# Hybrid layer: gated recurrence heads, windowed attention, gated feed-forward, normalisations

A Trainium2 kernel in Tile, and a series of changes to it. Each change is traced through the code, then its result is given.

The kernel processes 2048 tokens in two halves of 1024; each half runs a mixing phase and then the feed-forward phases `out_proj`, `gate_up` and `down`. Apart from the values that `project_v` makes for `hgrn`, the projections that `hgrn`, `attend` and `att_keys` use go through `unit`, which takes fp32 weights and activations split into high and low `F32R` parts and accumulates three TensorE products per block into two 512-column PSUM tiles. In the mixing phase four `hgrn` heads and four `attend` pairs are Python generators, and `ORDER` fixes the sequence in which their stages are issued. The units that open a half are computed before its stage loop, by the top-level code for the first half and at the end of `down` for the second, while `kcarry`, `vcarry` and `state` are allocated outside the loop over halves. Tile orders the engines by data dependences and by the slots of each pool tag.

## The inputs

The reference program's inputs, by name, type and shape:

~~~text
x: float32 [1, 2048, 1024]
norm_mix_w: float32 [1, 1024]
w_in: float32 [1, 1024, 2816]
b_attn: float32 [1, 768]
lb_logits: float32 [2, 512]
hg_norm_w: float32 [1, 128]
sinks: float32 [1, 8]
w_out: float32 [1, 1024, 1024]
norm_ffn_w: float32 [1, 1024]
w_gate: float32 [1, 1024, 2816]
w_up: float32 [1, 1024, 2816]
conv_w: float32 [1, 3, 2816]
conv_b: float32 [1, 2816]
w_down: float32 [1, 2816, 1024]
final_norm_w: float32 [1024]
~~~

## The kernel

This version passes the check below. Parts that the changes do not touch are left out, as marked.

~~~python
import math
from contextlib import ExitStack
import concourse.bass as bass
import concourse.tile as tile
from concourse import mybir
from concourse._compat import with_exitstack
F32 = mybir.dt.float32
F32R = mybir.dt.float32r
U32 = mybir.dt.uint32
I32 = mybir.dt.int32
AF = mybir.ActivationFunctionType
ALU = mybir.AluOpType
AX = mybir.AxisListType
PSUM = bass.MemoryType.PSUM
P = 128
D = 1024
KT = D // P
S = 2048
HALF = 1024
NH = S // HALF
TT = HALF // P
NB = HALF // 512
HG = 4
ATT_J = 4
HD = 64
FF = 2816
FT = FF // P
EPS = 1e-6
PIECES = [2, 2, 2, 2, 2, 1]
GA = 1152
OPS = ["B11", "T1", "B21", "T2", "T3", "B22", "T4"]
QUADS = ["A11", "A12", "A21", "A22"]
PRODUCTS = [("P1", "A11", "B11"), ("P5", "S1", "T1"), ("P6", "S2", "T2"), ("P3", "S4", "B22"),
            ("P7", "S3", "T3"), ("P2", "A12", "B21"), ("P4", "A22", "T4")]
AFTER = {2: 'po'}
UP_AFTER = 'T2'
ORDER = ("f0 q0 l0 k0 qa0 sc0 v0 v1 f1 pv0 pw0 q1 s0 p0 l1 qa1 sc1 f2 q2 s1 p1 pv1 pw1 vb0 l2 qa2 sc2 f3 q3 s2 p2 pv2 pw2 l3 qa3 sc3 s3 p3 pv3 pw3 g0 g1 m4 m5 m6 g2 m0 m1 g3 m7 m2 m3").split()
LEVELS = [1, 2, 4, 8, 16, 32, 64]
VISITS = [[[0], [1]], [[2, 4]], [[8, 16]], [[32, 64]]]
NEG = -1.0e30
UT = 7
RAW = 3
VB = 2
TURNED_PAIRS = 4
KV_HOME = "f"
V_HELD = 2
V_ORDER = (3, 2, 1, 0)
TURNED_HEADS = 4
@with_exitstack
def hymba_layer(ctx: ExitStack, tc: tile.TileContext, a: dict, out: bass.AP, rows_out: bass.AP):
    nc = tc.nc
    def pool(name, bufs=1, space=None, stack=ctx, **kw):
        if space is not None:
            kw["space"] = space
        return stack.enter_context(tc.tile_pool(name=name, bufs=bufs, **kw))
# ... lines 56 to 65 left out
    def ps(kind, name):
        return spaces[kind].tile([P, 512], F32, tag=kind, name=name)
    aux = ("hg", "at")
    def halves():
        return [(b, slice(b * 512, (b + 1) * 512)) for b in range(NB)]
    nmw = cp.tile([P, 16], F32, name="nmw")[:, 0:KT]
    nc.scalar.dma_start(nmw, a["norm_mix_w"])
    ident = cp.tile([P, P], F32, name="ident")
    state = cp.tile([P, HG, P], F32, name="state")
    warm = cp.tile([P, 32], F32, name="warm")[:, 0:1]
# ... lines 76 to 80 left out
    halo = cp.tile([P, FT, 2], F32, name="halo")
    nc.vector.memset(halo, 0.0)
    kc = dp.tile([P, 2, P], F32, name="kcarry")
    vc = dp.tile([P, P], F32, name="vcarry")
# ... lines 85 to 87 left out
    def constants():
        C.own = cp.tile([P, P], F32, name="own")
        C.ownT = cp.tile([P, P], F32, name="ownT")
        for t, op, sgn in ((C.own, ALU.is_ge, 1), (C.ownT, ALU.is_ge, -1)):
            nc.gpsimd.memset(t, 1.0)
            nc.gpsimd.affine_select(out=t, in_=t, compare_op=op, fill=0.0, base=0,
                                    pattern=[[-sgn, P]], channel_multiplier=sgn)
        C.lmask = {}
        for m in LEVELS[:5]:
            t = cp.tile([P, 2, 64], F32, name=f"lmask{m}")
            nb = 64 // m
            nc.gpsimd.memset(t, 1.0)
            for side in range(2):
                ts = t[:, side]
                nc.gpsimd.affine_select(out=ts, in_=ts, compare_op=ALU.is_ge, fill=0.0, base=-side * m,
                                        pattern=[[-2 * m, nb], [0, m]], channel_multiplier=1)
                nc.gpsimd.affine_select(out=ts, in_=ts, compare_op=ALU.is_ge, fill=0.0, base=m - 1 + side * m,
                                        pattern=[[2 * m, nb], [0, m]], channel_multiplier=-1)
            C.lmask[m] = t
        battn = C.battn = cp.tile([P, 6], F32, name="battn")
        nc.sync.dma_start(battn, a["b_attn"])
        C.bq = cp.tile([P, ATT_J], F32, name="bq")
        nc.vector.tensor_scalar(C.bq, battn[:, 0:ATT_J], 0.125, None, op0=ALU.mult)
        C.hgw = cp.tile([P, 1], F32, name="hgw")
        nc.sync.dma_start(C.hgw, a["hg_norm_w"])
        nc.vector.tensor_scalar(C.hgw, C.hgw, 0.5, None, op0=ALU.mult)
        C.sinkb = cp.tile([P, ATT_J, 2], F32, name="sinkb")
        nc.sync.dma_start(C.sinkb.rearrange("p j k -> p (j k)"), a["sinks"].to_broadcast([P, 8]))
        C.nfw = cp.tile([P, KT], F32, name="nfw")
        nc.sync.dma_start(C.nfw, a["norm_ffn_w"])
        C.fnw = cp.tile([P, KT], F32, name="fnw")
        nc.sync.dma_start(C.fnw, a["final_norm_w"])
        C.cw = cp.tile([P, FT, 4], F32, name="cw")
        nc.sync.dma_start(C.cw, a["conv"])
        lbl = cp.tile([P, 2, HG], F32, name="lbl")
        nc.sync.dma_start(lbl, a["lb_logits"])
        lbm = cp.tile([P, HG], F32, name="lbm")
        nc.vector.tensor_tensor(lbm, lbl[:, 0], lbl[:, 1], op=ALU.max)
        lbe = cp.tile([P, 2, HG], F32, name="lbe")
        nc.vector.tensor_tensor(lbe, lbl, lbm.unsqueeze(1).to_broadcast([P, 2, HG]), op=ALU.subtract)
        nc.scalar.activation(lbe, lbe, AF.Exp)
        nc.vector.tensor_tensor(lbm, lbe[:, 0], lbe[:, 1], op=ALU.add)
        nc.vector.reciprocal(lbm, lbm)
        C.lb = cp.tile([P, HG], F32, name="lb")
        nc.vector.tensor_tensor(C.lb, lbe[:, 0], lbm, op=ALU.mult)
        C.omlb = cp.tile([P, HG], F32, name="omlb")
        nc.vector.tensor_scalar(C.omlb, C.lb, -0.5, 0.5, op0=ALU.mult, op1=ALU.add)
        nc.vector.tensor_scalar(C.lb, C.lb, 0.5, 0.5, op0=ALU.mult, op1=ALU.add)
    made = []
    def sums(dst, acc):
        n = acc.shape[-1] // P
        for c0 in range(0, n, 4):
            k = min(4, n - c0)
            st = ps(aux[c0 // 4 % 2], "pst")
            for c in range(k):
                nc.tensor.transpose(st[:, c * P:(c + 1) * P], acc[:, (c0 + c) * P:(c0 + c + 1) * P], ident)
            nc.vector.tensor_reduce(dst[:, c0:c0 + k], st[:, 0:k * P].rearrange("p (c t) -> p c t", c=k),
                                    axis=AX.X, op=ALU.add)
    def rsqrt(ss, n, scale, keep=None):
        ms = sp.tile([P, n], F32, tag=f"ms{n}", name="ms")
# ... lines 148 to 151 left out
        y = sp.tile([P, n], F32, tag=f"y{n}{keep}", name="y")
# ... lines 153 to 156 left out
        t = sp.tile([P, n], F32, tag=f"t{n}", name="t")
# ... lines 158 to 162 left out
    def raw4(src):
        t = wp.tile([P, D], F32, tag="raw", name="raw", bufs=RAW)
        if src is not None:
            nc.sync.dma_start(t, src)
        return t
    def prep(src, slots=False, parts=(slice(0, D),)):
        raw = raw4(None)
        hi, lo = [hp.tile([P, D], F32R, tag="m", name=f"w{t}", bufs=KT) if slots else
                  wp.tile([P, D], F32R, tag=t, name=f"w{t}", bufs=2) for t in ("hi", "lo")]
        for c in parts:
            nc.sync.dma_start(raw[:, c], src[:, c])
            nc.scalar.copy(hi[:, c], raw[:, c])
            nc.vector.tensor_tensor(lo[:, c], raw[:, c], hi[:, c].bitcast(F32), op=ALU.subtract)
        return hi, lo
    def unit(src, X, name, order=range(KT), kind="mm", then={}, in_turn=False):
        hi, lo = src if isinstance(src, tuple) else prep(src)
        o = [ps(aux[b] if kind == "aux" else kind, f"{name}{b}") for b in range(NB)]
        order = list(order)
        for both in [[h] for h in halves()] if in_turn else [halves()]:
            for i, kt in enumerate(order):
                if i in then:
                    then[i]()
                wh, wl = hi[:, kt * P:(kt + 1) * P], lo[:, kt * P:(kt + 1) * P]
                xh, xl = X[kt]
                for w, x, f, l in ((wh, xh, kt == order[0], False), (wh, xl, False, False),
                                   (wl, xh, False, kt == order[-1])):
                    for b, bs in both:
                        nc.tensor.matmul(o[b], w, x[:, bs], start=f, stop=l)
        return o
    def new_x():
        return (xp.tile([P, HALF], F32R, tag="xh", name="XH", bufs=KT),
                xp.tile([P, HALF], F32R, tag="xl", name="XL", bufs=KT))
    def split(src, w=None, eng=None, dst=None):
        h, l = dst or new_x()
        if w is None:
            nc.scalar.copy(h, src)
            (eng or nc.vector).tensor_tensor(l, src, h.bitcast(F32), op=ALU.subtract)
        else:
            nc.scalar.activation(h, src, AF.Identity, scale=w)
            nc.vector.scalar_tensor_tensor(l, src, w, h.bitcast(F32), op0=ALU.mult, op1=ALU.subtract)
        return h, l
    class Stats:
        def __init__(self, acc, sq=None, eng=None, k=0):
            self.acc, self.sq, self.eng, self.k = acc, sq, eng or [nc.vector], k
        def halves(self):
            n = self.acc.shape[-1] // 2
            return [Stats(self.acc[:, i * n:(i + 1) * n], self.sq, self.eng, self.k) for i in range(2)]
        def add(self, src):
            t = self.acc if self.k == 0 else self.sq()[:, 0:src.shape[-1]] if self.sq else src
            nc.scalar.activation(t, src, AF.Square)
            if self.k:
                self.eng[self.k % len(self.eng)].tensor_tensor(self.acc, self.acc, t, op=ALU.add)
            self.k += 1
        def inverse(self, keep):
            n = self.acc.shape[-1]
            nt = n // P
            self.rs = rsqrt(self.acc, nt, 1.0 / D, keep)
            return made[-1]
        def spread(self, bank=None):
            n = self.acc.shape[-1]
            w = min(n, 512)
            for b in range(n // w):
                pb = ps(aux[b % 2 if bank is None else bank], "pinv")[:, 0:w]
                for c in range(w // P):
                    i = b * w // P + c
                    nc.tensor.transpose(pb[:, c * P:(c + 1) * P], self.rs[:, i:i + 1].to_broadcast([P, P]), ident)
                if bank is not None:
                    return pb
                nc.scalar.copy(self.acc[:, b * w:(b + 1) * w], pb)
    def inv_tile():
        return xp.tile([P, HALF], F32, tag="inv", name="invb", bufs=1)
    def slot(name):
        return hp.tile([P, HALF], F32, tag="m", name=name, bufs=KT)
    def load(hf, X, stage):
        st = Stats(inv_tile())
        for kt in range(KT):
            x = stage()
            X.append(new_x())
            nc.sync.dma_start(x, a["xP"][kt, :, hf * HALF:(hf + 1) * HALF])
            split(x, nmw[:, kt:kt + 1], dst=X[kt])
            st.add(x)
            yield st
    def load_first(X, W):
        st = Stats(inv_tile())
        wait, todo = [], {0: [(0, 0, 512)], 1: [(1, 0, 512)], 2: [(0, 512, D), (1, 512, D)]}
        raws = [raw4(None) for _ in range(2)]
        W += [[wp.tile([P, D], F32R, tag=t, name=f"w{t}", bufs=2) for t in ("hi", "lo")] for _ in range(2)]
        def weights(n):
            for u, c0, c1 in todo.pop(n, ()):
                c = slice(c0, c1)
                hi, lo = W[u]
                nc.sync.dma_start(raws[u][:, c], a[("w_f", "w_q")[u]][0][:, c])
                nc.scalar.copy(hi[:, c], raws[u][:, c])
                nc.vector.tensor_tensor(lo[:, c], raws[u][:, c], hi[:, c].bitcast(F32), op=ALU.subtract)
        weights(0)
        for kt in range(KT):
            x = slot("x")
            X.append(new_x())
            for c in [bs for _, bs in halves()] if kt == 0 else [slice(0, HALF)]:
                nc.sync.dma_start(x[:, c], a["xP"][kt, :, c])
                split(x[:, c], nmw[:, kt:kt + 1], dst=[t[:, c] for t in X[kt]])
            weights(kt + 1)
            wait.append(x)
            if kt >= 3:
                st.add(wait.pop(0))
        for x in wait:
            st.add(x)
        return st
    def first_unit(X, W, i, then={}, kind="mm"):
        return unit(tuple(W[i]) if W else a[("w_f", "w_q")[i]][0], X, ("f", "hq")[i], kind=kind, then=then)
    def blocks(t, turn=False):
        v = t.rearrange("p (g r) -> p g r", r=32)
        return v[:, :, ::-1] if turn else v
    def across(t, base, dims, r=slice(0, P)):
        v = t[r, :]
        return bass.AP(v.tensor, v.offset + base, [list(v.ap[0])] + dims)
    def turned(p, tag, bufs, src, dst):
        t = p.tile([P, 4, 8, 32], F32, tag=tag, name="turn", bufs=bufs)
        nc.vector.transpose(t, src.rearrange("p n (c j) -> p c n j", j=32))
        for a in range(4):
            for c in range(4):
                eng = nc.gpsimd if c % 2 else nc.sync
                eng.dma_start(dst[32 * c:32 * c + 32, a], t[32 * a:32 * a + 32, c])
    def rows(kv):
        return slice(kv * HD, (kv + 1) * HD)
    def att_keys(hf, kv, X, invb, p):
        KS = p.tile([P, 2, P + HALF], F32R, name="KS")
        V = p.tile([P, 1 + TT, P], F32, name="V")
        if hf:
            nc.sync.dma_start(KS.bitcast(F32)[:, :, 0:P], kc)
            nc.sync.dma_start(V[:, 0], vc)
        kT, vT = [p.tile([P, HALF], F32, tag=tag, name=n, bufs=2) for n, tag in (("kT", KV_HOME), ("vT", KV_HOME))]
        for jj, dst in ((ATT_J, kT), (ATT_J + 1, vT)):
            o = kv[jj - ATT_J] or unit(a["w_att"][jj], X, "kv")
            for b, bs in halves():
                nc.vector.tensor_tensor(blocks(dst[:, bs], b), blocks(o[b]), blocks(invb[:, bs]), op=ALU.mult)
                nc.scalar.activation(dst[:, bs], dst[:, bs], AF.Identity, bias=C.battn[:, jj:jj + 1])
        for kv in range(2):
            r, other = rows(kv), rows(1 - kv)
            nc.scalar.copy(KS[r, kv, P:], kT[r])
            nc.vector.tensor_tensor(KS[other, kv, P:], kT[r], KS[r, kv, P:].bitcast(F32), op=ALU.subtract)
        for b in range(NB):
            pv = ps("at", "pv")
            for i in range(4):
                t0 = (b * 4 + i) * P
                nc.tensor.transpose(pv[:, i * P:(i + 1) * P], vT[:, t0:t0 + P], ident)
            nc.scalar.copy(V[:, 1 + 4 * b:5 + 4 * b].rearrange("p a b -> p (a b)"), pv)
        if hf + 1 < NH:
            nc.sync.dma_start(kc, KS.bitcast(F32)[:, :, HALF:HALF + P])
            nc.sync.dma_start(vc, V[:, TT])
        VD = p.tile([P, TT, P], F32, name="VD")
        if hf:
            nc.vector.tensor_tensor(VD, V[:, 1:], V[:, 0:TT], op=ALU.subtract)
        else:
            nc.scalar.copy(VD[:, 0], V[:, 1])
            nc.vector.tensor_tensor(VD[:, 1:], V[:, 2:], V[:, 1:TT], op=ALU.subtract)
        return KS, V, VD
    def attend(hf, j, X, invb, keys, mix, p):
        o = unit(a["w_att"][j], X, "q")
        qT = slot(f"att{j}")
        for b, bs in halves():
            nc.vector.scalar_tensor_tensor(blocks(qT[:, bs], b), blocks(o[b]), 0.125, blocks(invb[:, bs]),
                                           op0=ALU.mult, op1=ALU.mult)
            nc.scalar.activation(qT[:, bs], qT[:, bs], AF.Identity, bias=C.bq[:, j:j + 1])
        yield
        KS, V, VD = keys
        scs = []
        for g in range(NB):
            sc = p.tile([P, 2, 4, P], F32, tag="sc", name="sc", bufs=2)
            gs = slice(g * 512, (g + 1) * 512)
            for kv in range(2):
                r, other = rows(kv), rows(1 - kv)
                qx = p.tile([P, 2, 512], F32R, tag="pp", name="qx", bufs=3)
                qh, ql = qx[:, 0], qx[:, 1]
                nc.scalar.copy(qh[r], qT[r, gs])
                nc.scalar.copy(qh[other], qT[r, gs])
                nc.vector.tensor_tensor(ql[r], qT[r, gs], qh[r].bitcast(F32), op=ALU.subtract)
                nc.scalar.copy(ql[other], ql[r].bitcast(F32))
                for i0 in (0, 2):
                    pb = ps("at", "psc")
                    first = hf == 0 and g == 0 and i0 == 0
                    for i in range(2):
# ... lines 345 to 348 left out
                        for t, qx in enumerate((qh, ql)):
                            nc.tensor.matmul(o, qx[:, (i0 + i) * P:(i0 + i + 1) * P], KS[:, kv, ks],
                                             start=t == 0, stop=t == 1)
                    pv = pb.rearrange("p (i w k) -> p i w k", i=2, w=2)
                    dst = sc[:, kv, i0:i0 + 2]
                    if first:
                        nc.vector.memset(dst[:, 0], NEG)
                        nc.scalar.copy(dst[:, 1], pv[:, 1, 0])
                    else:
                        nc.scalar.copy(dst, pv[:, :, 0])
                    nc.vector.copy_predicated(
                        dst, C.own.bitcast(U32).unsqueeze(1).to_broadcast([P, 2, P]), pv[:, :, 1])
            m = p.tile([P, 2, 4], F32, tag="mx", name="m", bufs=2)
# ... lines 362 to 365 left out
            es = p.tile([P, 2, 4], F32, tag="es", name="es", bufs=2)
            nc.vector.tensor_tensor(es, sk, m, op=ALU.subtract)
            nc.vector.tensor_scalar(m, m, -1.0, None, op0=ALU.mult)
            den = p.tile([P, 2, 4], F32, tag="den", name="den", bufs=2)
            for kv in range(2):
                for i in range(4):
                    nc.scalar.activation(sc[:, kv, i], sc[:, kv, i], AF.Exp, bias=m[:, kv, i:i + 1],
                                         accum_out=den[:, kv, i:i + 1])
            nc.scalar.activation(es, es, AF.Exp)
# ... lines 375 to 377 left out
            if j < TURNED_PAIRS:
                pt = p.tile([P, 4, 8, 32], F32, tag="sc", name="pt", bufs=2)
# ... lines 380 to 383 left out
        def values(g, n0, whole, own):
            oT = ps("at", "poT")
            for i in range(4):
                n = n0 + i
                noprev = hf == 0 and n == 0
                for w, (vv, pr) in enumerate(((VD, own), (V, whole))):
                    for kv in (1, 0) if not (w and noprev) else ():
                        r = rows(kv)
                        mm = nc.tensor.matmul(oT[r, i * P:(i + 1) * P], vv[:, n, r], pr[:, 4 * kv + i],
                                              start=w == 0, stop=noprev or w == 1)
            return mm, oT
        def done(g, oT):
            gs = slice(g * 512, (g + 1) * 512)
            if j < ATT_J - 1 or "m7" in ORDER:
                nc.scalar.copy(qT[:, gs], oT)
                mix[4 + j] = qT
            else:
                if g == 0:
                    mix[4 + j] = new_x()
                h, l = mix[4 + j]
                nc.scalar.copy(h[:, gs], oT)
                nc.vector.tensor_tensor(l[:, gs], oT, h[:, gs].bitcast(F32), op=ALU.subtract)
        mk = C.ownT.rearrange("p (a q) -> p a q", a=4).unsqueeze(1)
        if j < TURNED_PAIRS:
            both = []
            for sc in scs:
                own = p.tile([P, 8, 4, 32], F32, tag="pp", name="po", bufs=3)
                whole = sc.rearrange("p a n q -> p n a q")
                nc.vector.tensor_tensor(own, whole, mk.to_broadcast([P, 8, 4, 32]), op=ALU.mult)
                both.append((whole, own))
            last, oTs = None, {}
            for g in (1, 0):
# ... lines 416 to 422 left out
        for g, sc in enumerate(scs):
            own = p.tile([P, 8, 4, 32], F32, tag="pp", name="po", bufs=3)
            whole = p.tile([P, 8, 4, 32], F32, tag="pp", name="pw", bufs=3)
            for kv in range(2):
                pt = ps("at", "ppt")
                for i in range(4):
                    nc.tensor.transpose(pt[:, i * P:(i + 1) * P], sc[:, kv, i], ident)
                ptv = pt.rearrange("p (n a q) -> p n a q", n=4, a=4)
                bs = slice(4 * kv, 4 * kv + 4)
                nc.scalar.copy(whole[:, bs].rearrange("p n a q -> p (n a q)"), pt)
                nc.vector.tensor_tensor(own[:, bs], ptv, mk.to_broadcast([P, 4, 4, 32]), op=ALU.mult)
            done(g, values(g, g * 4, whole, own)[1])
            yield
    def hgrn(hf, h, X, invb, vs, WG, gates, mix, p, fu=None, qu=None, f=None):
        fu = fu or unit(a["w_f"][h], X, "f")
        f = f or p.tile([P, HALF], F32, tag="f", name="f", bufs=2)
        for b, bs in halves():
            nc.vector.tensor_tensor(f[:, bs], fu[b], invb[:, bs], op=ALU.mult)
            nc.scalar.activation(f[:, bs], f[:, bs], AF.Tanh, scale=0.5)
        yield
        qu = qu or unit(a["w_q"][h], X, "hq")
        q = slot(f"hg{h}")
        for b, bs in halves():
            nc.vector.scalar_tensor_tensor(q[:, bs], qu[b], 128.0 ** -0.5, invb[:, bs], op0=ALU.mult, op1=ALU.mult)
        nc.scalar.activation(f, f, AF.Identity, scale=C.omlb[:, h:h + 1], bias=C.lb[:, h:h + 1])
        yield
        K = p.tile([P, HALF], F32, tag="K", name="K", bufs=1)
        nc.scalar.activation(K, f, AF.Identity, scale=-1.0, bias=1.0)
        Q = p.tile([P, HALF], F32, tag="Q", name="Q", bufs=1)
        nc.vector.tensor_tensor(Q, q, f, op=ALU.mult)
        ST = (hp.tile([P, 2, TT, 64], F32, tag="m", name="ST", bufs=KT) if h < HG - 1 else
              p.tile([P, 2, TT, 64], F32, tag="t4", name="ST", bufs=2))
        nc.gpsimd.memset(ST[rows(1), 0], 0.0)
        Fs = {1: f}
        def sides(m):
            n, nu = 64 // m, TT // 2
            return ([[512 - m, 2], [P, nu], [2 * m, n], [1, m]], [[512 + m, 2], [P, nu], [2 * m, n], [1, m]])
        def gather(m):
            G = p.tile([P, 512], F32, tag="G", name="G", bufs=2)
            GQ = p.tile([P, 512], F32, tag="GQ", name="GQ", bufs=2)
            if m == 32:
                for t, src, w in ((G, K, 0), (GQ, Q, 1)):
                    nc.scalar.copy(t.rearrange("p (b m) -> p b m", m=m),
                                   src.rearrange("p (b w m) -> p b w m", w=2, m=m)[:, :, w])
                return G, GQ
            far, near = sides(m)
            nc.scalar.copy(across(G, 0, [[m, 2], [P, TT // 2], [2 * m, 64 // m], [1, m]]), across(K, 0, near))
            nc.scalar.copy(across(GQ, 0, [[256, 2], [64, TT // 2], [m, 64 // m], [1, m]]), across(Q, m, far))
            return G, GQ
        def decay(m):
# ... lines 473 to 487 left out
            Fn = p.tile([P, nb], F32, tag=f"F{m}", name=f"F{m}", bufs=1 + m // 64)[:, 0:nb]
            nc.vector.tensor_tensor(Fn, Fv[:, :, 0], Fv[:, :, 1], op=ALU.mult)
            Fs[2 * m] = Fn
        def scores(m, pl, at, parts):
# ... lines 492 to 496 left out
            elif m < 32:
                G, GQ = parts
# ... lines 499 to 503 left out
            elif m == 32:
                G, GQ = parts
# ... lines 506 to 538 left out
        def gate():
            gu = unit(WG.get(h, a["w_g"][h]), X, "g")
            s = p.tile([P, HALF], F32, tag="f", name="sg", bufs=2)
            t = p.tile([P, HALF], F32, tag="f", name="ug", bufs=2) if late else q
# ... lines 543 to 581 left out
        Kn = p.tile([P, TT, P], F32, tag="t4", name="Kn", bufs=2)
# ... lines 583 to 589 left out
        SS = p.tile([P, TT, P], F32, tag="SS", name="SS", bufs=1)
# ... lines 591 to 605 left out
        on = p.tile([P, TT, P], F32, tag="t4", name="on", bufs=2)
        ss = p.tile([P, TT], F32, tag="ss", name="ss", bufs=2)
# ... lines 608 to 648 left out
    def project_v(g, X, rs, p, V4):
        if g == 0:
            V4["v"] = [p.tile([P, TT, P], F32, tag="v", name="v", bufs=VB) for _ in range(2)]
            V4["w"] = {}
            V4["kept"] = dp.tile([2, P, TT, P], F32, name="vkept")
# ... lines 654 to 682 left out
    def values_back(V4, p):
        v = [p.tile([P, TT, P], F32, tag="v", name="v", bufs=VB) for _ in range(2)]
        for t, kept in zip(v, V4["kept"]):
            nc.sync.dma_start(t, kept)
        return v
    def split_into(h, l, src, eng=None):
        nc.scalar.copy(h, src)
        return (eng or nc.vector).tensor_tensor(l, src, h.bitcast(F32), op=ALU.subtract)
    class Operands:
        def __init__(self, p):
            self.p, self.t = p, {}
        def get(self, op, i):
            if (op, i // 2) not in self.t:
                if op in ("B11", "T1", "B21"):
                    pl, tags, n = self.p, ("xh2", "xl2"), 6
                else:
                    pl, tags, n = xp, ("xh", "xl"), KT
                self.t[op, i // 2] = [pl.tile([P, 2, 512], F32R, tag=t, name=op, bufs=n) for t in tags]
            h, l = self.t[op, i // 2]
            return h[:, i % 2], l[:, i % 2]
    def out_proj(hf, M, p):
# ... lines 704 to 707 left out
        sts = [Stats(acc[:, bs], lambda: p.tile([P, 512], F32, tag="ut", name="sq", bufs=UT)) for _, bs in halves()]
# ... lines 709 to 711 left out
        W = [prep(a["w_out"][d], d == 2) for d in range(3)]
        first = None
        for d in range(KT):
            t = slot(f"h{d}")
            nc.sync.dma_start(t, a["xT"][d, :, hf * HALF:(hf + 1) * HALF])
            if d == KT - 2:
                W += [prep(a["w_out"][k]) for k in (d, d + 1)]
                first = prep_pair(a["w_gate"][0], a["w_gate"][1],
                                  lambda n, shape=[P, D]: p.tile(shape, F32R, tag="dd" if n == "dd" else "ga", name=n,
                                                                 bufs=1 if n == "dd" else 2),
                                  lambda n: p.tile([P, 512], F32, tag="ut", name=n, bufs=UT))
# ... lines 723 to 728 left out
            k = dp.tile([P, HALF], F32, name=f"keep{hf}{d}")
            kept.append(k)
            u = v[d - 4] if d >= 4 else None
            w = [t[:, bs] if d < KT - 1 else p.tile([P, 512], F32, tag="ut", name="v7", bufs=UT) for _, bs in halves()]
# ... lines 733 to 740 left out
            if d < 4:
                split_into(*ops.get("B11", d), t[:, lo])
                t1 = p.tile([P, 512], F32, tag="ut", name="t1", bufs=UT)
# ... lines 744 to 754 left out
    def prep_pair(src1, src2, home=None, ut=None, raws=None):
        r1, r2 = raws or (raw4(src1), raw4(src2))
        lo, hi = slice(0, 512), slice(512, D)
        def ring():
            return (wp.tile([P, D], F32R, tag="hi", name="whi", bufs=2),
                    wp.tile([P, D], F32R, tag="lo", name="wlo", bufs=2))
        def m(name, shape=[P, D], dt=F32R):
            return hp.tile(shape, dt, tag="m", name=name, bufs=KT)
        A = None if home else ring()
# ... lines 764 to 767 left out
        else:
            S = m("S", [P, D], F32)
            S1, S2, S4 = S[:, lo], S[:, hi], r1[:, hi]
        B = Sh, Sl = [(home or m)(n) for n in ("Sh", "Sl")]
# ... lines 772 to 780 left out
        if not A:
            A = ring()
            split_into(*A, r1)
        R = ring()
# ... lines 785 to 790 left out
    def pair_unit(W, ops, p, evac, then={}, ahead=False):
        def prod(o, w, t, more=False):
            wh, wl = W[w]
            then.pop(w, lambda: None)()
            for i in range(4):
                xh, xl = ops.get(t, i)
                ws = slice(i * P, (i + 1) * P)
                nc.tensor.matmul(o, wh[:, ws], xh, start=i == 0 and not more, stop=False, skip_group_check=more)
                nc.tensor.matmul(o, wh[:, ws], xl, start=False, stop=False, skip_group_check=more)
                nc.tensor.matmul(o, wl[:, ws], xh, start=False, stop=i == 3, skip_group_check=more)
        def out(o, name):
            t = p.tile([P, 512], F32, tag="ut", name=name, bufs=UT)
            nc.scalar.copy(t, o)
            return t
        X = ps("mm", "X")
        prod(X, "A11", "B11")
        s1 = out(X, "s1")
        Y = ps("hg", "Y")
        if ahead:
            prod(Y, "S1", "T1")
        Z = ps("at", "Z")
# ... lines 812 to 825 left out
    def gate_up(hf, ops, hs, nxt, p):
        acts = {op: [dp.tile([P, n, 512], F32, name=f"act{hf}{op}{i}") for i, n in enumerate(PIECES)] for op in OPS}
# ... lines 828 to 830 left out
        for pr in range(FT // 2):
            f0 = 2 * pr
            W, nxt = nxt, None
            ga = [p.tile([P, GA], F32, tag="ga", name="ga", bufs=2)[:, 0:2 + HALF] for _ in range(2)]
            def gate(i, j, x, y):
                dst = ga[i][:, 2 + j * 512:2 + (j + 1) * 512]
                iv = invb[:, j * 512:(j + 1) * 512]
                if y is not None:
                    nc.vector.tensor_tensor(dst, x, y, op=ALU.add)
                    x = dst
                later.append(lambda: nc.vector.tensor_tensor(dst, x, iv, op=ALU.mult))
                if pr:
                    flush()
            def flush():
                while later:
                    later.pop(0)()
# ... lines 847 to 866 left out
            def up(i, j, x, y):
                dst = ys[i][:, j * 512:(j + 1) * 512]
                if y is not None:
                    nc.vector.tensor_tensor(y, x, y, op=ALU.add)
                    x = y
                nc.vector.tensor_tensor(dst, x, dst, op=ALU.mult)
            W = nxt
# ... lines 874 to 891 left out
    def down(hf, kept, acts, p):
        lo, hi = slice(0, 512), slice(512, HALF)
        final = hf + 1 == NH
        NP = len(PIECES)
        todo = [(name, w, t, j) for name, w, t in PRODUCTS for j in range(NP)]
        S = {}
        def w_raw(q, j, home=(p, "xl2", 6)):
            pl, tag, n = home
            t = pl.tile([P, PIECES[j], 512], F32, tag=tag, name="wr", bufs=n)
            nc.sync.dma_start(t, a["w_down"][QUADS.index(q), :, 2 * j:2 * j + PIECES[j]])
            return t
        def w_op(w, j):
            if w == "S1":
                r1, r2 = w_raw("A21", j), w_raw("A22", j)
                t = S[j] = p.tile([P, PIECES[j], 512], F32, tag="xh2", name="S", bufs=6)
# ... lines 907 to 919 left out
        def prep_piece(k):
            name, w, op, j = todo[k]
            raw = wp.tile([P, PIECES[j], 512], F32, tag="raw", name="raw", bufs=RAW)
# ... lines 923 to 932 left out
            for t, (pl, tags, n) in zip((raw, src), homes):
                h, l = [pl.tile([P, PIECES[j], 512], F32R, tag=g, name=g + "d", bufs=n) for g in tags]
# ... lines 935 to 938 left out
        def load_h():
            for d in range(KT):
                t = slot(f"h{d}")
                nc.sync.dma_start(t, kept[d])
                hh.append(t)
        def weigh(d, bs):
            t = hh[d][:, bs]
            nc.scalar.activation(t, t, AF.Identity, scale=C.fnw[:, d:d + 1])
        def add(t, o):
            nc.vector.tensor_tensor(t, t, o, op=ALU.add)
        def done(st, d, bs):
            st.add(hh[d][:, bs])
            weigh(d, bs)
# ... lines 952 to 964 left out
        if final:
            fw = p.tile([P, 512], F32, name="fw")
# ... lines 967 to 969 left out
        for k, (name, _, _, j) in enumerate(todo):
            if k + 2 < len(todo):
                ready[k + 2] = prep_piece(k + 2)
            if j == 0:
# ... lines 974 to 979 left out
                if name == "P3":
                    acc = inv_tile() if final else wp.tile([P, HALF], F32, tag="raw", name="sums", bufs=RAW)
                    s1, s2 = [Stats(acc[:, bs], lambda: p.tile([P, 512], F32, tag="ut", name="fsq", bufs=UT))
                              for bs in (lo, hi)]
                if name == "P2" and not final:
                    stage = iter(("xh2", "xl2") * (KT // 2))
                    loading = load(hf + 1, X, lambda: p.tile([P, HALF], F32, tag=next(stage), name="x", bufs=6))
            if not final and k >= end - 3:
                xs = next(loading, xs)
            if final and k == end:
                break
            if k == end + 1:
                s2.inverse("o2")
            elif k == end + 3:
                s2.spread()
                finish(hf, hh, s2, hi, nc.sync)
            for d in range(4):
                product(k, o[d], d)
            if j + 1 < NP:
                continue
            for d in range(4):
                h1, h2 = hh[d], hh[d + 4]
                if name in ("P1", "P2"):
                    add(h1[:, lo], o[d])
                elif name in ("P6", "P3"):
                    add(h1[:, hi], o[d])
                elif name in ("P5", "P7"):
                    add(h2[:, hi], o[d])
                    if final and name == "P7":
# ... lines 1009 to 1011 left out
                if name == "P3":
                    done(s2, d, hi)
                elif name == "P7":
                    done(s2, d + 4, hi)
                elif name == "P2":
                    done(s1, d, lo)
                elif name == "P4":
                    done(s1, d + 4, lo)
        if final:
            for k in range(end + 3, len(todo)):
                ready[k] = prep_piece(k)
            last_rows(hf, hh, s1, fw, ready, range(end, len(todo)), p,
                      {(0, 1): lambda: s2.inverse("o2"),
                       (0, 3): lambda: (s2.spread(), finish(hf, hh, s2, hi, nc.sync))})
            return None
        fq = [first_unit(X, None, 0, {3: lambda: s1.inverse("o"), 7: lambda: xs.inverse("x")}, "aux")]
        fq.append(first_unit(X, None, 1, {2: lambda: (s1.spread(), finish(hf, hh, s1, lo, nc.sync)), 4: xs.spread}))
        return X, fq, xs.acc, xs.rs, unit(a["w_att"][ATT_J], X, "kv")
    def last_rows(hf, hh, st, fw, ready, pieces, p, then):
        base = None
        def ut(name, n=512):
            return p.tile([P, n], F32, tag="ut", name=name, bufs=UT)
        def small(name):
            return sp.tile([P, 1], F32, tag=name, name=name)
        for tb in range(4):
            ts = slice(tb * P, (tb + 1) * P)
            o = ps("mm", "rows")
            for d in range(4):
                nc.tensor.matmul(o[:, d * P:(d + 1) * P], hh[d + 4][:, ts], ident, start=d == 0, stop=False,
                                 is_transpose=True, skip_group_check=True)
            for n, k in enumerate(pieces):
                then.pop((tb, n), lambda: None)()
                if (tb, n) == (0, 4):
                    base = sp.tile([P, 4], F32, tag="base", name="base")
                    sums(base, st.acc)
                    nc.vector.tensor_scalar(base, base, 1.0 / D, EPS, op0=ALU.mult, op1=ALU.add)
                    half = sp.tile([P, 4], F32, tag="half", name="half")
                    nc.vector.tensor_scalar(half, base, -0.5, None, op0=ALU.mult)
                if (tb, n) == (0, 5):
                    o1 = ps("at", "rows1")
                    for d in range(4):
                        nc.tensor.transpose(o1[:, d * P:(d + 1) * P], hh[d][:, 3 * P:4 * P], ident)
                    y1 = ut("y1")
                    nc.scalar.copy(y1, o1)
                (ah, al), (wh, wl) = ready[k]
                for i in range(wh.shape[1]):
                    l = k == pieces[-1] and i + 1 == wh.shape[1]
                    nc.tensor.matmul(o, ah[:, i, ts], wh[:, i], start=False, stop=False, skip_group_check=True)
                    nc.tensor.matmul(o, ah[:, i, ts], wl[:, i], start=False, stop=False, skip_group_check=True)
                    nc.tensor.matmul(o, al[:, i, ts], wh[:, i], start=False, stop=l, skip_group_check=True)
            ss, sq = small("ssr"), ut("sqr")
            nc.scalar.activation(sq, o, AF.Square, accum_out=ss)
            ms, mh, y, t = small("msr"), small("mhr"), small("yr"), small("tr")
            nc.vector.tensor_scalar(ms, ss, 1.0 / D, base[:, tb:tb + 1], op0=ALU.mult, op1=ALU.add)
            nc.scalar.activation(t, ms, AF.Sqrt)
            nc.vector.reciprocal(y, t)
            nc.vector.tensor_scalar(mh, ss, -0.5 / D, half[:, tb:tb + 1], op0=ALU.mult, op1=ALU.add)
            for _ in range(1):
                nc.vector.tensor_scalar(t, y, y, mh, op0=ALU.mult, op1=ALU.mult)
                nc.vector.tensor_scalar(y, t, 1.5, y, op0=ALU.add, op1=ALU.mult)
            r = sq
            for c in (slice(0, 256), slice(256, 512)):
                nc.vector.scalar_tensor_tensor(r[:, c], o[:, c], y, fw[:, c], op0=ALU.mult, op1=ALU.mult)
                nc.sync.dma_start(rows_out[tb, :, c], r[:, c])
            if tb == 3:
                for c in (slice(0, 256), slice(256, 512)):
                    nc.scalar.activation(y1[:, c], y1[:, c], AF.Identity, scale=y)
                    nc.scalar.dma_start(rows_out[4, :, c], y1[:, c])
            def spread(tb=tb, ts=ts, y=y):
                inv = ps("at", "pinv")
                nc.tensor.transpose(inv[:, 0:P], y.to_broadcast([P, P]), ident)
                for d in range(4):
                    h = hh[d][:, ts]
                    nc.vector.tensor_tensor(h, h, inv[:, 0:P], op=ALU.mult)
                    nc.sync.dma_start(out[d, :, hf * HALF + tb * P:hf * HALF + (tb + 1) * P], h)
            then[(tb + 1, 3)] = spread
    def finish(hf, hh, st, bs, eng, inv=None):
        for d in range(KT):
            t = hh[d][:, bs]
            nc.vector.tensor_tensor(t, t, st.acc if inv is None else inv, op=ALU.mult)
            eng.dma_start(out[d, :, hf * HALF + bs.start:hf * HALF + bs.stop], t)
    X, W = [], []
    xs = load_first(X, W)
    fq = [first_unit(X, W, i) for i in range(2)]
    constants()
    xs.inverse("x")
    kv0 = unit(a["w_att"][ATT_J], X, "kv", kind="aux", then={4: xs.spread})
    nxt = X, fq, xs.acc, xs.rs, kv0
    for hf in range(NH):
        X, fq, invb, rs, kv0 = nxt
        with ExitStack() as st:
            p = pool(f"mix{hf}", stack=st, reuse_waits="tile")
            keys, f0 = [], None
            if hf == 0:
                f0 = p.tile([P, HALF], F32, tag="f", name="f", bufs=2)
                for b, bs in halves():
                    nc.scalar.copy(f0[:, bs], fq[0][b])
                fq[0] = [f0[:, bs] for _, bs in halves()]
            mix = [None] * KT
            vs, V4 = [], {}
            M, WG, gates = {}, {}, {}
            heads = [hgrn(hf, h, X, invb, vs, WG, gates, mix, p, *(() if h else (*fq, f0))) for h in range(HG)]
            pairs = [attend(hf, h, X, invb, keys, mix, p) for h in range(HG)]
            for name in ORDER:
                stage, n = name[:-1], int(name[-1])
                if stage in ("f", "q", "l", "s", "p"):
                    next(heads[n])
                elif stage in ("qa", "sc", "pv", "pw"):
                    next(pairs[n])
                elif stage == "k":
                    keys += att_keys(hf, [kv0, None], X, invb, p)
                elif stage == "g":
                    gates[n]()
                elif stage == "w":
                    WG[n] = prep(a["w_g"][n])
                elif stage == "v":
                    vs += project_v(n, X, rs, p, V4)
                elif stage == "vb":
                    vs += values_back(V4, p)
                else:
                    M[n] = split(mix[n], C.hgw if n < TURNED_HEADS else None)
            for n in (7, 3):
                M.setdefault(n, mix[n])
        with ExitStack() as st:
            p = pool(f"ffn{hf}", stack=st, reuse_waits="tile")
            kept, ops, hs, first = out_proj(hf, M, p)
            acts = gate_up(hf, ops, hs, first, p)
            nxt = down(hf, kept, acts, p)
def _layout(i):
    import numpy as np
    def cols(w, idx):
        t = w[:, idx].reshape(KT, P, len(idx))
        return t.transpose(1, 0, 2).reshape(P, -1)
# ... lines 1145 to 1156 left out
    d = {
        "xT": x.T.reshape(KT, P, S),
        "xP": x[np.where(ar(S) // 512 % 2, ar(S) ^ 31, ar(S))].T.reshape(KT, P, S),
        "norm_mix_w": i["norm_mix_w"][0].reshape(KT, P).T,
        "w_q": np.stack([cols(w_in, h * P + ar(P)) for h in range(4)]),
        "w_f": np.stack([cols(w_in, 512 + h * P + ar(P)) for h in range(4)]),
        "w_v": w_v,
        "w_g": np.stack([cols(w_in, 1536 + h * P + ar(P)) for h in range(4)]),
        "w_att": np.stack([cols(w_in, c) for c in att]),
        "b_attn": np.stack([b[c - att0] for c in att], 1),
        "lb_logits": i["lb_logits"].reshape(2, HG, P).transpose(2, 0, 1),
# ... lines 1168 to 1180 left out
def kernel(**inputs):
# ... lines 1182 to 1186 left out
    aps = {k[3:]: nc.dram_tensor(k, v.shape, mybir.dt.from_np(v.dtype), kind="ExternalInput").ap()
           for k, v in arrays.items()}
    out = nc.dram_tensor("out", (KT, P, S), F32, kind="ExternalOutput").ap()
    rows = nc.dram_tensor("rows", (5, P, 512), F32, kind="ExternalOutput").ap()
# ... lines 1191 to 1200 left out
~~~

## The check

Each version is built for the chip and then run in the instruction-level simulator with its race detector on. The run must end, and the outputs must be finite and agree with the reference within bounds. A version can fail by a data race (a PSUM bank conflict among them), a semaphore race, a deadlock, NaN or inf, wrong values, a read of memory that it has not written, or a refusal by the build. The simulator fills memory that was never written with NaN and refuses most reads of bytes that still belong to an earlier tile. Tile gives a tile its slot at its first write; tiles of one tag take their slots in the order in which the code first writes them, while other ready work may be reordered; a deadlock over slots is found when the kernel is built.

## Change 1, to the kernel above

~~~diff
--- before.py
+++ after.py
@@ -269,7 +269,7 @@
             st.add(x)
         return st
     def first_unit(X, W, i, then={}, kind="mm"):
-        return unit(tuple(W[i]) if W else a[("w_f", "w_q")[i]][0], X, ("f", "hq")[i], kind=kind, then=then)
+        return unit(tuple(W[i]) if W else a["w_att"][ATT_J + i], X, "kv", kind=kind, then=then)
     def blocks(t, turn=False):
         v = t.rearrange("p (g r) -> p g r", r=32)
         return v[:, :, ::-1] if turn else v
~~~

When `first_unit` gets no prepared `W`, it now multiplies by `w_att[ATT_J + i]` under the name `kv` instead of block 0 of `w_f` or `w_q`. Two things are to be checked: whether the `fq` that `down` returns holds the projections head 0's `hgrn` takes as `fu` and `qu`, and whether the weights `load_first` stages in `W` are the same projections as that fallback.

`down` builds the second half's list with `first_unit(X, None, 0, ...)` and `first_unit(X, None, 1, ...)`. `None` selects the fallback, so with `ATT_J = 4` the two units multiply by `w_att[4]` and `w_att[5]`, the blocks that `att_keys` pairs with `kT` and `vT`. With `hf` equal to 1, `f0` stays `None` and head 0 receives `*fq`. A non-empty list is true, so `fu = fu or unit(a["w_f"][h], X, "f")` computes nothing, and neither does the line for `qu`. Head 0 takes its forget gate from the key projection and its query from the value projection.

`load_first` fills both entries of `W` from `a[("w_f", "w_q")[u]][0]`, and the top-level `first_unit(X, W, i)` uses those tuples. The staged weights and the fallback are therefore different projections. Tokens 0 to 1023 get the right gate and query. For tokens 1024 to 2047 the recurrence of head 0 runs on foreign columns, and its output enters the layer's result with wrong values.

Verdict: it gives wrong values.

Result: the version gave wrong values.

~~~text
output 0 (1, 2048, 1024): relative error 5.965e-01 (under 2e-2 is asked for); farthest at (0, 1684, 376): -62.13032913208008 for 55.958370208740234
~~~

## Change 2, to the kernel above

~~~diff
--- before.py
+++ after.py
@@ -34,7 +34,7 @@
             ("P7", "S3", "T3"), ("P2", "A12", "B21"), ("P4", "A22", "T4")]
 AFTER = {2: 'po'}
 UP_AFTER = 'T2'
-ORDER = ("f0 q0 l0 k0 qa0 sc0 v0 v1 f1 pv0 pw0 q1 s0 p0 l1 qa1 sc1 f2 q2 s1 p1 pv1 pw1 vb0 l2 qa2 sc2 f3 q3 s2 p2 pv2 pw2 l3 qa3 sc3 s3 p3 pv3 pw3 g0 g1 m4 m5 m6 g2 m0 m1 g3 m7 m2 m3").split()
+ORDER = ("f0 q0 l0 qa0 sc0 v0 v1 s0 f1 qa1 q1 p0 pv0 pw0 l1 sc1 f2 s1 q2 p1 pv1 pw1 vb0 qa2 l2 sc2 f3 s2 q3 p2 qa3 pv2 pw2 l3 sc3 s3 p3 pv3 pw3 g0 g1 m4 m5 m6 g2 m0 m1 g3 m7 m2 m3").split()
 LEVELS = [1, 2, 4, 8, 16, 32, 64]
 VISITS = [[[0], [1]], [[2, 4]], [[8, 16]], [[32, 64]]]
 NEG = -1.0e30
@@ -269,7 +269,7 @@
             st.add(x)
         return st
     def first_unit(X, W, i, then={}, kind="mm"):
-        return unit(tuple(W[i]) if W else a[("w_f", "w_q")[i]][0], X, ("f", "hq")[i], kind=kind, then=then)
+        return unit(tuple(W[i]) if W else a["w_att"][ATT_J + i], X, "kv", kind=kind, then=then)
     def blocks(t, turn=False):
         v = t.rearrange("p (g r) -> p g r", r=32)
         return v[:, :, ::-1] if turn else v
@@ -285,15 +285,15 @@
                 eng.dma_start(dst[32 * c:32 * c + 32, a], t[32 * a:32 * a + 32, c])
     def rows(kv):
         return slice(kv * HD, (kv + 1) * HD)
-    def att_keys(hf, kv, X, invb, p):
+    def att_keys(hf, kv, invb, p):
         KS = p.tile([P, 2, P + HALF], F32R, name="KS")
         V = p.tile([P, 1 + TT, P], F32, name="V")
         if hf:
             nc.sync.dma_start(KS.bitcast(F32)[:, :, 0:P], kc)
             nc.sync.dma_start(V[:, 0], vc)
-        kT, vT = [p.tile([P, HALF], F32, tag=tag, name=n, bufs=2) for n, tag in (("kT", KV_HOME), ("vT", KV_HOME))]
+        kT, vT = [p.tile([P, HALF], F32, tag="f", name=n, bufs=2) for n in ("kT", "vT")]
         for jj, dst in ((ATT_J, kT), (ATT_J + 1, vT)):
-            o = kv[jj - ATT_J] or unit(a["w_att"][jj], X, "kv")
+            o = kv[jj - ATT_J]
             for b, bs in halves():
                 nc.vector.tensor_tensor(blocks(dst[:, bs], b), blocks(o[b]), blocks(invb[:, bs]), op=ALU.mult)
                 nc.scalar.activation(dst[:, bs], dst[:, bs], AF.Identity, bias=C.battn[:, jj:jj + 1])
@@ -317,7 +317,7 @@
             nc.scalar.copy(VD[:, 0], V[:, 1])
             nc.vector.tensor_tensor(VD[:, 1:], V[:, 2:], V[:, 1:TT], op=ALU.subtract)
         return KS, V, VD
-    def attend(hf, j, X, invb, keys, mix, p):
+    def attend(hf, j, X, invb, KS, V, VD, mix, p):
         o = unit(a["w_att"][j], X, "q")
         qT = slot(f"att{j}")
         for b, bs in halves():
@@ -325,7 +325,6 @@
                                            op0=ALU.mult, op1=ALU.mult)
             nc.scalar.activation(qT[:, bs], qT[:, bs], AF.Identity, bias=C.bq[:, j:j + 1])
         yield
-        KS, V, VD = keys
         scs = []
         for g in range(NB):
             sc = p.tile([P, 2, 4, P], F32, tag="sc", name="sc", bufs=2)
@@ -433,14 +432,14 @@
                 nc.vector.tensor_tensor(own[:, bs], ptv, mk.to_broadcast([P, 4, 4, 32]), op=ALU.mult)
             done(g, values(g, g * 4, whole, own)[1])
             yield
-    def hgrn(hf, h, X, invb, vs, WG, gates, mix, p, fu=None, qu=None, f=None):
+    def hgrn(hf, h, X, invb, vs, WG, gates, mix, p, fu=None):
         fu = fu or unit(a["w_f"][h], X, "f")
-        f = f or p.tile([P, HALF], F32, tag="f", name="f", bufs=2)
+        f = p.tile([P, HALF], F32, tag="f", name="f", bufs=2)
         for b, bs in halves():
             nc.vector.tensor_tensor(f[:, bs], fu[b], invb[:, bs], op=ALU.mult)
             nc.scalar.activation(f[:, bs], f[:, bs], AF.Tanh, scale=0.5)
         yield
-        qu = qu or unit(a["w_q"][h], X, "hq")
+        qu = unit(a["w_q"][h], X, "hq")
         q = slot(f"hg{h}")
         for b, bs in halves():
             nc.vector.scalar_tensor_tensor(q[:, bs], qu[b], 128.0 ** -0.5, invb[:, bs], op0=ALU.mult, op1=ALU.mult)
@@ -1024,9 +1023,10 @@
                       {(0, 1): lambda: s2.inverse("o2"),
                        (0, 3): lambda: (s2.spread(), finish(hf, hh, s2, hi, nc.sync))})
             return None
-        fq = [first_unit(X, None, 0, {3: lambda: s1.inverse("o"), 7: lambda: xs.inverse("x")}, "aux")]
-        fq.append(first_unit(X, None, 1, {2: lambda: (s1.spread(), finish(hf, hh, s1, lo, nc.sync)), 4: xs.spread}))
-        return X, fq, xs.acc, xs.rs, unit(a["w_att"][ATT_J], X, "kv")
+        kv = [first_unit(X, None, 0, {3: lambda: s1.inverse("o"), 7: lambda: xs.inverse("x")}, "aux")]
+        kv.append(first_unit(X, None, 1, {2: lambda: (s1.spread(), finish(hf, hh, s1, lo, nc.sync)), 4: xs.spread}))
+        f0 = unit(a["w_f"][0], X, "f")
+        return X, kv, xs.acc, xs.rs, f0
     def last_rows(hf, hh, st, fw, ready, pieces, p, then):
         base = None
         def ut(name, n=512):
@@ -1092,34 +1092,27 @@
             eng.dma_start(out[d, :, hf * HALF + bs.start:hf * HALF + bs.stop], t)
     X, W = [], []
     xs = load_first(X, W)
-    fq = [first_unit(X, W, i) for i in range(2)]
+    kv = [first_unit(X, W, i) for i in range(2)]
     constants()
     xs.inverse("x")
-    kv0 = unit(a["w_att"][ATT_J], X, "kv", kind="aux", then={4: xs.spread})
-    nxt = X, fq, xs.acc, xs.rs, kv0
+    f0 = unit(a["w_f"][0], X, "f", kind="aux", then={4: xs.spread})
+    nxt = X, kv, xs.acc, xs.rs, f0
     for hf in range(NH):
-        X, fq, invb, rs, kv0 = nxt
+        X, kv, invb, rs, f0 = nxt
         with ExitStack() as st:
             p = pool(f"mix{hf}", stack=st, reuse_waits="tile")
-            keys, f0 = [], None
-            if hf == 0:
-                f0 = p.tile([P, HALF], F32, tag="f", name="f", bufs=2)
-                for b, bs in halves():
-                    nc.scalar.copy(f0[:, bs], fq[0][b])
-                fq[0] = [f0[:, bs] for _, bs in halves()]
+            KS, V, VD = att_keys(hf, kv, invb, p)
             mix = [None] * KT
             vs, V4 = [], {}
             M, WG, gates = {}, {}, {}
-            heads = [hgrn(hf, h, X, invb, vs, WG, gates, mix, p, *(() if h else (*fq, f0))) for h in range(HG)]
-            pairs = [attend(hf, h, X, invb, keys, mix, p) for h in range(HG)]
+            heads = [hgrn(hf, h, X, invb, vs, WG, gates, mix, p, None if h else f0) for h in range(HG)]
+            pairs = [attend(hf, h, X, invb, KS, V, VD, mix, p) for h in range(HG)]
             for name in ORDER:
                 stage, n = name[:-1], int(name[-1])
                 if stage in ("f", "q", "l", "s", "p"):
                     next(heads[n])
                 elif stage in ("qa", "sc", "pv", "pw"):
                     next(pairs[n])
-                elif stage == "k":
-                    keys += att_keys(hf, [kv0, None], X, invb, p)
                 elif stage == "g":
                     gates[n]()
                 elif stage == "w":
~~~

Keys and values are now made by `att_keys` before the stage loop from units computed first, head 0's `f0` unit follows them, and `ORDER` is rearranged. Two things are to be checked: whether the `W` that `load_first` fills holds the `w_att` columns `att_keys` expects, and whether `pv` can get an `at` bank while the first half's `f0` unit still occupies the `aux` banks.

`weights` in `load_first` still loads `a[("w_f", "w_q")[u]][0][:, c]` into both entries of `W`. The top-level `kv = [first_unit(X, W, i) for i in range(2)]` finds `W` non-empty and multiplies by those tuples, so the new `w_att[ATT_J + i]` fallback is not taken. `att_keys` now has only `o = kv[jj - ATT_J]`, with nothing to recompute. In the first half `kT` is head 0's forget projection and `vT` its query projection, each with the key or value bias added.

The first half's `f0` unit holds one `hg` and one `at` bank. Its `then={4: xs.spread}` takes another of each before the unit ends, exactly the demand `kv0` made, so `at` has at least two slots. The copy into `self.acc` returns the second one, and each `pv` can use it; that place holds.

All four pairs read these `KS`, `V` and `VD`, so attention is wrong for tokens 0 to 1023, and `kc` and `vc` carry the last wrong block into the second half.

Verdict: it gives wrong values.

Result: the version gave wrong values.

~~~text
output 0 (1, 2048, 1024): relative error 2.321e-01 (under 2e-2 is asked for); farthest at (0, 917, 58): 11.127039909362793 for 53.203975677490234
~~~

## Change 3, to the kernel above

~~~diff
--- before.py
+++ after.py
@@ -34,7 +34,7 @@
             ("P7", "S3", "T3"), ("P2", "A12", "B21"), ("P4", "A22", "T4")]
 AFTER = {2: 'po'}
 UP_AFTER = 'T2'
-ORDER = ("f0 q0 l0 k0 qa0 sc0 v0 v1 f1 pv0 pw0 q1 s0 p0 l1 qa1 sc1 f2 q2 s1 p1 pv1 pw1 vb0 l2 qa2 sc2 f3 q3 s2 p2 pv2 pw2 l3 qa3 sc3 s3 p3 pv3 pw3 g0 g1 m4 m5 m6 g2 m0 m1 g3 m7 m2 m3").split()
+ORDER = ("f0 q0 l0 qa0 sc0 v0 v1 s0 f1 q1 p0 pv0 pw0 l1 qa1 sc1 f2 s1 q2 p1 pv1 pw1 vb0 l2 qa2 sc2 f3 s2 q3 p2 qa3 pv2 pw2 l3 sc3 s3 p3 pv3 pw3 g0 g1 m4 m5 m6 g2 m0 m1 g3 m7 m2 m3").split()
 LEVELS = [1, 2, 4, 8, 16, 32, 64]
 VISITS = [[[0], [1]], [[2, 4]], [[8, 16]], [[32, 64]]]
 NEG = -1.0e30
@@ -42,7 +42,6 @@
 RAW = 3
 VB = 2
 TURNED_PAIRS = 4
-KV_HOME = "f"
 V_HELD = 2
 V_ORDER = (3, 2, 1, 0)
 TURNED_HEADS = 4
@@ -251,7 +250,7 @@
             for u, c0, c1 in todo.pop(n, ()):
                 c = slice(c0, c1)
                 hi, lo = W[u]
-                nc.sync.dma_start(raws[u][:, c], a[("w_f", "w_q")[u]][0][:, c])
+                nc.sync.dma_start(raws[u][:, c], a["w_att"][ATT_J + u][:, c])
                 nc.scalar.copy(hi[:, c], raws[u][:, c])
                 nc.vector.tensor_tensor(lo[:, c], raws[u][:, c], hi[:, c].bitcast(F32), op=ALU.subtract)
         weights(0)
@@ -285,15 +284,15 @@
                 eng.dma_start(dst[32 * c:32 * c + 32, a], t[32 * a:32 * a + 32, c])
     def rows(kv):
         return slice(kv * HD, (kv + 1) * HD)
-    def att_keys(hf, kv, X, invb, p):
+    def att_keys(hf, kv, invb, p):
         KS = p.tile([P, 2, P + HALF], F32R, name="KS")
         V = p.tile([P, 1 + TT, P], F32, name="V")
         if hf:
             nc.sync.dma_start(KS.bitcast(F32)[:, :, 0:P], kc)
             nc.sync.dma_start(V[:, 0], vc)
-        kT, vT = [p.tile([P, HALF], F32, tag=tag, name=n, bufs=2) for n, tag in (("kT", KV_HOME), ("vT", KV_HOME))]
+        kT, vT = [p.tile([P, HALF], F32, tag="f", name=n, bufs=2) for n in ("kT", "vT")]
         for jj, dst in ((ATT_J, kT), (ATT_J + 1, vT)):
-            o = kv[jj - ATT_J] or unit(a["w_att"][jj], X, "kv")
+            o = kv[jj - ATT_J]
             for b, bs in halves():
                 nc.vector.tensor_tensor(blocks(dst[:, bs], b), blocks(o[b]), blocks(invb[:, bs]), op=ALU.mult)
                 nc.scalar.activation(dst[:, bs], dst[:, bs], AF.Identity, bias=C.battn[:, jj:jj + 1])
@@ -317,7 +316,7 @@
             nc.scalar.copy(VD[:, 0], V[:, 1])
             nc.vector.tensor_tensor(VD[:, 1:], V[:, 2:], V[:, 1:TT], op=ALU.subtract)
         return KS, V, VD
-    def attend(hf, j, X, invb, keys, mix, p):
+    def attend(hf, j, X, invb, KS, V, VD, mix, p):
         o = unit(a["w_att"][j], X, "q")
         qT = slot(f"att{j}")
         for b, bs in halves():
@@ -325,7 +324,6 @@
                                            op0=ALU.mult, op1=ALU.mult)
             nc.scalar.activation(qT[:, bs], qT[:, bs], AF.Identity, bias=C.bq[:, j:j + 1])
         yield
-        KS, V, VD = keys
         scs = []
         for g in range(NB):
             sc = p.tile([P, 2, 4, P], F32, tag="sc", name="sc", bufs=2)
@@ -433,14 +431,14 @@
                 nc.vector.tensor_tensor(own[:, bs], ptv, mk.to_broadcast([P, 4, 4, 32]), op=ALU.mult)
             done(g, values(g, g * 4, whole, own)[1])
             yield
-    def hgrn(hf, h, X, invb, vs, WG, gates, mix, p, fu=None, qu=None, f=None):
+    def hgrn(hf, h, X, invb, vs, WG, gates, mix, p, fu=None):
         fu = fu or unit(a["w_f"][h], X, "f")
-        f = f or p.tile([P, HALF], F32, tag="f", name="f", bufs=2)
+        f = p.tile([P, HALF], F32, tag="f", name="f", bufs=2)
         for b, bs in halves():
             nc.vector.tensor_tensor(f[:, bs], fu[b], invb[:, bs], op=ALU.mult)
             nc.scalar.activation(f[:, bs], f[:, bs], AF.Tanh, scale=0.5)
         yield
-        qu = qu or unit(a["w_q"][h], X, "hq")
+        qu = unit(a["w_q"][h], X, "hq")
         q = slot(f"hg{h}")
         for b, bs in halves():
             nc.vector.scalar_tensor_tensor(q[:, bs], qu[b], 128.0 ** -0.5, invb[:, bs], op0=ALU.mult, op1=ALU.mult)
@@ -1024,9 +1022,10 @@
                       {(0, 1): lambda: s2.inverse("o2"),
                        (0, 3): lambda: (s2.spread(), finish(hf, hh, s2, hi, nc.sync))})
             return None
-        fq = [first_unit(X, None, 0, {3: lambda: s1.inverse("o"), 7: lambda: xs.inverse("x")}, "aux")]
-        fq.append(first_unit(X, None, 1, {2: lambda: (s1.spread(), finish(hf, hh, s1, lo, nc.sync)), 4: xs.spread}))
-        return X, fq, xs.acc, xs.rs, unit(a["w_att"][ATT_J], X, "kv")
+        kv = [first_unit(X, None, 0, {3: lambda: s1.inverse("o"), 7: lambda: xs.inverse("x")}, "aux")]
+        kv.append(first_unit(X, None, 1, {2: lambda: (s1.spread(), finish(hf, hh, s1, lo, nc.sync)), 4: xs.spread}))
+        f0 = unit(a["w_f"][0], X, "f")
+        return X, kv, xs.acc, xs.rs, f0
     def last_rows(hf, hh, st, fw, ready, pieces, p, then):
         base = None
         def ut(name, n=512):
@@ -1092,34 +1091,27 @@
             eng.dma_start(out[d, :, hf * HALF + bs.start:hf * HALF + bs.stop], t)
     X, W = [], []
     xs = load_first(X, W)
-    fq = [first_unit(X, W, i) for i in range(2)]
+    kv = [first_unit(X, W, i) for i in range(2)]
     constants()
     xs.inverse("x")
-    kv0 = unit(a["w_att"][ATT_J], X, "kv", kind="aux", then={4: xs.spread})
-    nxt = X, fq, xs.acc, xs.rs, kv0
+    f0 = unit(a["w_f"][0], X, "f", kind="aux", then={4: xs.spread})
+    nxt = X, kv, xs.acc, xs.rs, f0
     for hf in range(NH):
-        X, fq, invb, rs, kv0 = nxt
+        X, kv, invb, rs, f0 = nxt
         with ExitStack() as st:
             p = pool(f"mix{hf}", stack=st, reuse_waits="tile")
-            keys, f0 = [], None
-            if hf == 0:
-                f0 = p.tile([P, HALF], F32, tag="f", name="f", bufs=2)
-                for b, bs in halves():
-                    nc.scalar.copy(f0[:, bs], fq[0][b])
-                fq[0] = [f0[:, bs] for _, bs in halves()]
+            KS, V, VD = att_keys(hf, kv, invb, p)
             mix = [None] * KT
             vs, V4 = [], {}
             M, WG, gates = {}, {}, {}
-            heads = [hgrn(hf, h, X, invb, vs, WG, gates, mix, p, *(() if h else (*fq, f0))) for h in range(HG)]
-            pairs = [attend(hf, h, X, invb, keys, mix, p) for h in range(HG)]
+            heads = [hgrn(hf, h, X, invb, vs, WG, gates, mix, p, None if h else f0) for h in range(HG)]
+            pairs = [attend(hf, h, X, invb, KS, V, VD, mix, p) for h in range(HG)]
             for name in ORDER:
                 stage, n = name[:-1], int(name[-1])
                 if stage in ("f", "q", "l", "s", "p"):
                     next(heads[n])
                 elif stage in ("qa", "sc", "pv", "pw"):
                     next(pairs[n])
-                elif stage == "k":
-                    keys += att_keys(hf, [kv0, None], X, invb, p)
                 elif stage == "g":
                     gates[n]()
                 elif stage == "w":
~~~

`att_keys` now runs before the stage loop on two units computed first, `load_first` stages `w_att` weights, head 0's `f0` unit follows, and `ORDER` is rearranged. Two things are to be checked: whether `pv` can get an `at` bank while the first half's `f0` unit awaits evacuation, and whether `first_unit` without `W` computes the key and value projections that `att_keys` consumes in the second half.

The first half's `f0` unit has kind `aux`, so its two outputs take one `hg` and one `at` bank. At step 4 of that unit `xs.spread` runs two rounds and takes one more bank of each tag, the same demand that `kv0` made in the kernel above; `at` therefore has at least two slots. `nc.scalar.copy(self.acc[:, b * w:(b + 1) * w], pb)` ends the use of that second bank. Each `pv` then needs one bank for four transposes and one copy into `V`, so it does not wait for head 0 to evacuate `f0`.

`load_first` now stages `a["w_att"][ATT_J + u]`, so the first half's `kv` holds keys and values. `first_unit` keeps `a[("w_f", "w_q")[i]][0]` for an empty `W`, and `down` calls it twice with `None`. In the second half `att_keys` takes `o = kv[jj - ATT_J]` without recomputing: `kT` becomes head 0's forget projection and `vT` its query projection. All four pairs attend to these, so tokens 1024 to 2047 come out wrong.

Verdict: it gives wrong values.

Result: the version gave wrong values.

~~~text
output 0 (1, 2048, 1024): relative error 2.191e-01 (under 2e-2 is asked for); farthest at (0, 1756, 63): 53.15153503417969 for 12.333106994628906
~~~
